# A change to a kernel

A Trainium2 kernel in raw Bass. Each change is traced through the code before it is run; then its result is given, and at the end why.

## The inputs

From the reference program:

~~~python
D_MODEL = 1024
BATCH = 1
SEQ = 256
DEPTH = 2
N_META = 16
EPS = 1e-6
SSD_D_INNER = 2 * D_MODEL
SSD_HEAD_DIM = 64
SSD_HEADS = SSD_D_INNER // SSD_HEAD_DIM
SSD_GROUPS = 8
SSD_HPG = SSD_HEADS // SSD_GROUPS
SSD_STATE = 128
SSD_CONV = 4
SSD_CHUNK = 128
SSD_CONV_DIM = SSD_D_INNER + 2 * SSD_GROUPS * SSD_STATE
SSD_IN_DIM = SSD_D_INNER + SSD_CONV_DIM + SSD_HEADS
MLA_HEADS = 16
MLA_NOPE = 64
MLA_ROPE = 32
MLA_V = 64
MLA_QK = MLA_NOPE + MLA_ROPE
MLA_Q_RANK = 384
MLA_KV_RANK = 256
MLA_IN_DIM = MLA_Q_RANK + MLA_KV_RANK + MLA_ROPE
ROPE_THETA = 10000.0
ATTN_BLOCK = 128
D_FF = 4 * D_MODEL
N_SSD_LAYERS = (DEPTH + 1) // 2
N_MLA_LAYERS = DEPTH // 2
N_MEM = 256
RMS_EPS = 1e-6
N_SUBNORMS = 6
ML_HEADS = 4
ML_QK_DIM = D_MODEL // 2 // ML_HEADS
ML_V_DIM = D_MODEL // ML_HEADS
ML_CHUNK = 64
ML_GATE_CAP = 15.0
ML_IN_WIDTH = 2 * ML_HEADS * ML_QK_DIM + 2 * D_MODEL + 2 * ML_HEADS
SB_HEADS = 16
SB_HEAD_DIM = D_MODEL // SB_HEADS
SB_BLOCK = 128
XA_HEADS = 4
def setup_inputs(seed=0):
    out = dict(first_inputs(seed))
    for name, value in second_inputs(seed + 1).items():
        if name != "x":
            out[name + "_2"] = value
    return out
def setup_inputs(seed=0):
    import zlib
    import numpy as np
    out = dict(_drawn_inputs(seed))
    spreads = {}
    factors = {'ssd_norm': 2.672,
     'mla_q_a_norm': 8.0,
     'mla_kv_a_norm': 8.0,
     'mla_q_norm': 8.0,
     'mla_k_norm': 8.0,
     'mem_norm_gain_2': 28.159,
     'ml_head_gain_2': 51.136,
     'norm_gains_2': 4.818}
    for name, (base, spread) in spreads.items():
        noise = np.random.default_rng([zlib.crc32(name.encode()), seed]).standard_normal(out[name].shape)
        drawn = base * np.exp(spread * noise) if base else spread * noise
        out[name] = __import__('jax').numpy.asarray(drawn.astype(out[name].dtype))
    for name, factor in factors.items():
        out[name] = (out[name] * factor).astype(out[name].dtype)
    return out
~~~

## The kernel

This version passes the check below. Parts that the changes do not touch are left out, as marked.

~~~python
from contextlib import ExitStack
import concourse.bass as bass
from concourse import mybir
ALU = mybir.AluOpType
ACT = mybir.ActivationFunctionType
AX = mybir.AxisListType
F32 = mybir.dt.float32
F32R = mybir.dt.float32r
T1 = 272
T2 = 256
NMETA = 16
TILES = [(0, 16), (16, 128), (144, 128)]
LATENT = (3, 4, 5, 0, 1, 2)
QUART = [(0, 6), (6, 6), (12, 5), (17, 5)]
# ... lines 15 to 17 left out
_at = 0
for _n, _w in [("eps", 1), ("one", 1), ("lnmix", 16), ("ones", 128), ("ident", 128), ("tri", 128), ("convw", 128),
# ... lines 20 to 26 stand in the diff
    _at += _w
NCOL = _at
NFIRST = COLS["ntge"][0]
KC = {
# ... lines 31 to 37 left out
NWS = 4
LEAD = 3
LEAD_LO = 2
def make_plan():
# ... lines 42 to 44 left out
    def mlp(l):
        up = [[(f"up{l}", 0, 8 * q + j) for j in range(8)] for q in range(4)]
        down = [[(f"down{l}", q, m) for m in range(8)] for q in range(4)]
# ... lines 48 to 55 stand in the diff
    def out(name, fill):
        return [(name, 0, m) for m in range(8)] + fill
# ... lines 58 to 69 left out
PLAN = make_plan()
AT = {b: i for i, b in enumerate(PLAN)}
# ... lines 72 to 89 left out
    def then_inc(self, sem, n):
        return self
class Queue:
    def __init__(self, eng):
        self.eng, self.seen, self.i, self.fed, self.tab, self.root = eng, {}, 0, 0, "", None
    def wait_ge(self, sem, n):
        if self.eng is None:
            return
        assert n >= 1, sem.name
        if self.seen.get(sem.name, 0) < n:
            self.seen[sem.name] = n
            self.eng.wait_ge(sem, n)
    def block(self, name, r, m):
        i = self.i
        assert PLAN[i] == (name, r, m), (PLAN[i], name, r, m)
        self.i += 1
        return i
    def matmul(self, o, l, r, start, stop, skip=False):
        return self.eng.matmul(o, l, r, start=start, stop=stop, skip_group_check=skip) if self.eng else Nothing()
    def transpose(self, o, i, ident):
        return self.eng.transpose(o, i, ident) if self.eng else Nothing()
    def activation(self, o, i, f, scale=1.0, bias=0.0, accum=None):
        if self.eng is None:
            return Nothing()
        if accum is None:
            return self.eng.activation(o, i, f, bias=bias, scale=scale)
        return self.eng.activation(o, i, f, bias=bias, scale=scale, accum_out=accum)
# ... lines 117 to 121 left out
    def tt(self, o, a, b, op):
        return self.eng.tensor_tensor(o, a, b, op) if self.eng else Nothing()
    def ts(self, o, a, s1, op0, s2=None, op1=None):
        if self.eng is None:
            return Nothing()
        if op1 is None:
            return self.eng.tensor_scalar(o, a, s1, None, op0)
        return self.eng.tensor_scalar(o, a, s1, s2, op0, op1)
    def stt(self, o, a, s, b, op0, op1):
        if self.eng is None:
            return Nothing()
        return self.eng.scalar_tensor_tensor(out=o, in0=a, scalar=s, in1=b, op0=op0, op1=op1)
    def copy(self, o, a):
        return self.eng.tensor_copy(o, a) if self.eng else Nothing()
    def recip(self, o, a):
        return self.eng.reciprocal(o, a) if self.eng else Nothing()
    def red(self, o, a, op, negate):
        return self.eng.tensor_reduce(o, a, AX.X, op, negate=negate) if self.eng else Nothing()
    def scan(self, o, a, b, v, op0, op1):
        return self.eng.tensor_tensor_scan(o, a, b, v, op0, op1) if self.eng else Nothing()
    def mset(self, o, v):
        return self.eng.memset(o, v) if self.eng else Nothing()
    def dma(self, o, i):
        return self.eng.dma_start(o, i) if self.eng else Nothing()
def bc(ap, n):
    return ap.unsqueeze(1).broadcast_to([ap.shape[0], n, ap.shape[1]])
def bl(ap, n):
    return ap.unsqueeze(2).broadcast_to([ap.shape[0], ap.shape[1], n])
def build_program(nc, cpack, xin, memin, W, out):
    with ExitStack() as ctx:
        def sb(name, shape, dt=F32):
            return ctx.enter_context(nc.sbuf_tensor(name, shape, dt))
        def sem(name):
            return ctx.enter_context(nc.semaphore(name))
        sigs = []
        def sig(name):
            sigs.append(Sig(sem(name)))
            return sigs[-1]
        cp = sb("cp", [128, NCOL])
        def cc(name, i=0, w=None, p0=0, p1=128):
            a, full = COLS[name]
            return cp[p0:p1, a + i:a + i + (full - i if w is None else w)]
# ... lines 164 to 166 left out
        ASH = sb("ASH", [128, 16, T1], F32R)
        ASL = sb("ASL", [128, 16, T1], F32R)
        RAW = sb("RAW", [128, NRAW, 1024])
        WH = sb("WH", [128, NWS, 1024], F32R)
        WL = sb("WL", [128, NWS, 1024], F32R)
        SCR = sb("SCR", [128, 16128])
        Rbuf = sb("Rbuf", [128, 6, T1])
        SQ = sb("SQ", [128, 8, T1])
        TMP = sb("TMP", [128, 8, T1])
        MX2 = sb("MX2", [128, 16])
        RM = sb("RM", [128, T2])
        banks = [ctx.enter_context(nc.psum_tensor(f"pb{i}", [128, 512], F32)) for i in range(8)]
        SUMS = banks[7]
        RST, RPO, RR2, RKV, RG0, RG1 = range(6)
        def row(n, T):
            return Rbuf[:, n, 0:T]
# ... lines 183 to 200 left out
        hi, lo = sig("w_high"), sig("w_low")
        use = sig("block_done")
        evd, eva = sig("evicted_dve"), sig("evicted_act")
        high, hn = sig("hn_high"), sig("hn_low")
        square, pair, summed = sig("square"), sig("pair_added"), sig("squares_summed")
        lnr, rough, nw, rms = sig("ln_of_sum"), sig("rms_rough"), sig("newton_step"), sig("rms_done")
        ah, al = sig("as_high"), sig("as_low")
# ... lines 208 to 217 left out
        def dve_split(q, i):
            while q.fed < min(i + LEAD_LO + 1, len(PLAN)):
                j = q.fed
                q.fed += 1
                n = KC[PLAN[j][0]] * 128
                q.wait_ge(*hi[j])
                q.tt(WL[:, j % NWS, 0:n], RAW[:, j % NRAW, 0:n], WH[:, j % NWS, 0:n].bitcast(F32),
                     ALU.subtract).then_inc(*lo(j))
        def load(q, j):
            name, r, m = PLAN[j]
            if j >= NRAW:
                q.wait_ge(*lo[j - NRAW])
            q.dma(RAW[:, j % NRAW, 0:KC[name] * 128], W[name][r, m]).then_inc(s_raw[j % NRAW], 16)
        def bank_of(i):
            name, r, m = PLAN[i]
            return banks[m // 2 % 2 if name == "wqb" else i % 3]
# ... lines 234 to 241 stand in the diff
            elif i >= 3:
                q.wait_ge(*(eva if PLAN[i - 3][0] in ("up0", "up1", "wk") else evd)[i - 3])
        def pe_block(q, name, r, m, T, xs):
# ... lines 245 to 253 stand in the diff
                q.wait_ge(*ready)
                q.matmul(o, wh, xh, k == 0, False)
                q.matmul(o, wh, xl, False, False)
# ... lines 257 to 259 left out
        def act_block(q, name, r, m, T):
            i = q.block(name, r, m)
            act_split(q, i)
            return i, bank_of(i)[:, 0:T]
        def dve_block(q, name, r, m, T):
            i = q.block(name, r, m)
            dve_split(q, i)
            return i, bank_of(i)[:, 0:T]
        def hn_chunks(key):
            T = NORMS[key][3]
            return [(HNH[:, c, 0:T], HNL[:, c, 0:T], hn[key, c]) for c in range(8)]
        def as_chunks(tag, c0, n, T, by=1):
            return [(ASH[:, c0 + c, 0:T], ASL[:, c0 + c, 0:T], al[tag, c // by]) for c in range(n)]
# ... lines 273 to 303 left out
        def act_table(q, key, r, T, D, free=None):
# ... lines 305 to 335 left out
        def act_part(q, tag, c, dst, src, free, *ready, scale=1.0):
            for w in ready:
                q.wait_ge(*w)
            if free:
                q.wait_ge(*free)
            q.activation(dst, src, ACT.Copy, scale).then_inc(*ah(tag, c))
        def dve_part(q, tag, c, dst, src, h):
            q.wait_ge(*ah[tag, c])
            q.tt(dst, src, h.bitcast(F32), ALU.subtract).then_inc(*al(tag, c))
# ... lines 345 to 364 left out
        ident, tap, tanh, silu = sig("conv_base"), sig("conv_tap"), sig("tanh"), sig("silu")
# ... lines 366 to 894 left out
        kpr = carve(2, T1)
        Kt = carve(16, T1)
        vtk = carve(2, 1024)
        vmt = carve(8, 128)
        Qt = carve(2, 512)
# ... lines 900 to 912 stand in the diff
        IDR = sb("IDR", [128, 128], F32R)
        CMR = sb("CMR", [128, 128], F32R)
        QSQ = SQ[:, 0:4, :].rearrange("p a b -> p (a b)")[:, 0:1024].rearrange("p (a b) -> p a b", b=512)
        SC = 96 ** -0.5
        maskr = sig("mask_rounded")
# ... lines 918 to 937 stand in the diff
        def pe_kv_roots(q):
            q.wait_ge(*rms["mla"])
            for c in range(2):
                q.wait_ge(*square["kv", c])
                t = q.matmul(SUMS[:, 0:T1], cc("ones"), SQ[:, 3 + c, 0:T1], c == 0, c == 1)
            t.then_inc(*summed("kv"))
            q.wait_ge(*ksq[0])
# ... lines 945 to 950 left out
        def pe_q_roots(q):
            q.wait_ge(*rms["col", "kv"])
            for n in range(2):
                for j in range(3):
                    q.wait_ge(*square["q", j])
                    t = q.matmul(banks[5][:, n:n + 1], SQ[:, 5 + j, QTILES[n]:QTILES[n] + 128], cc("i384"), j == 0, j == 2)
# ... lines 957 to 963 stand in the diff
        def pe_values(q):
            i0, i1 = q.block("wv", 0, 0), q.block("wv", 0, 1)
            for k in range(2):
                q.wait_ge(*al["meta", k])
                q.wait_ge(*lo[(i0, i1)[k]])
            for v in range(6):
# ... lines 970 to 973 left out
                for k, i in enumerate((i0, i1)):
# ... lines 975 to 979 left out
                    wh, wl = WH[:, i % NWS, 512 * f:512 * f + 512], WL[:, i % NWS, 512 * f:512 * f + 512]
# ... lines 981 to 985 left out
                if v < 5:
# ... lines 987 to 1030 stand in the diff
                q.wait_ge(*kw[h])
                if p:
                    q.wait_ge(*ex[h - 2])
                else:
                    q.wait_ge(*vev[5])
                for n, (c0, w) in enumerate(SEGS):
                    o = 256 * e + 128 * n
                    qry = Qt[:, p % 2, o:o + 128]
                    if e:
                        q.matmul(b[:, c0:c0 + w], qry, Kt[:, h, 0:w], n == 0, False, True)
# ... lines 1041 to 1064 stand in the diff
            for n in range(2):
                c = p_columns(1, n, -32)
                t = q.transpose(banks[6][0:32, 256 + 128 * n:384 + 128 * n], P[:, c:c + 32], cc("ident"))
            t.then_inc(*tp2(p))
        def pe_outputs(q, p):
            o = banks[7]
            if p:
                q.wait_ge(*al["o", p - 1])
            else:
# ... lines 1074 to 1096 stand in the diff
                pe_block(q, "mlain", 0, j, T1, xs)
                if n == 0:
                    pe_rest(q, "mla", T1)
                if n == 3:
                    pe_kv_roots(q)
# ... lines 1102 to 1132 stand in the diff
                     scale=cc("qan", j, 1) if j < 3 else cc("kvan", j - 3, 1))
# ... lines 1134 to 1140 left out
            q.activation(SQ[:, s, 0:T1], ql[:, j, :], ACT.Square).then_inc(*square(key, c))
        def act_columns(q, key, c0, n):
            q.wait_ge(*rcs[key])
# ... lines 1144 to 1153 stand in the diff
                    act_table(q, "mla", row(RST, T1), T1, 1024, r2[0])
                if j < 5:
                    act_lat(q, j)
                else:
                    q.wait_ge(*evd[AT["mlain", 0, 5]])
                    q.activation(kpr[64:96, 1, :], kpr[64:96, 0, :], ACT.Square).then_inc(*ksq(0))
                if n == 3:
                    act_table(q, "kv", row(RKV, T1), T1, 256)
# ... lines 1162 to 1219 stand in the diff
                act_norm(q, "mlp1", m, evd[i], use[AT["mlain", 0, 2]])
        def dve_low_lat(q, j):
            q.wait_ge(*ah["lat", j])
            q.stt(ASL[:, j, 0:T1], ql[:, j, :], cc("qan", j, 1) if j < 3 else cc("kvan", j - 3, 1),
                  ASH[:, j, 0:T1].bitcast(F32), ALU.mult, ALU.subtract).then_inc(*al("lat", j))
            if j > 2:
                q.wait_ge(*ah["meta", j - 3])
                q.stt(LML[:, j - 3, :].rearrange("p (a b) -> p a b", b=16),
# ... lines 1228 to 1245 stand in the diff
            n, f = divmod(v, 2)
            b = banks[VBANK[v]]
            q.wait_ge(*(vps[v] if v < 5 else use[AT["wv", 0, 1]]))
            q.wait_ge(*rms["col", "kv"])
            if n == 0:
                q.stt(vmt[0:32, 4 * f:4 * f + 4, :], b[0:32, :].rearrange("p (a b) -> p a b", b=128), RC[0:32, 2:3],
# ... lines 1252 to 1257 stand in the diff
            for n, j in enumerate(LATENT):
                i, b = dve_block(q, "mlain", 0, j, T1)
                if n == 0:
                    dve_newton(q, "mla", R, SUMS[:, 0:T1], 1024, rough["mla"])
                    q.wait_ge(*rms["mla"])
# ... lines 1263 to 1266 left out
                else:
                    q.tt(kpr[64:128, 0, :], b[64:128, :], R[64:128, :], ALU.mult).then_inc(*evd(i))
# ... lines 1269 to 1365 stand in the diff
                q.wait_ge(*xadd[0, 3, m])
                q.tt(X[:, m, NMETA:T1], X[:, m, NMETA:T1], b, ALU.add).then_inc(*evd(i))
# ... lines 1368 to 1375 stand in the diff
        Y = carve(8, T2)
# ... lines 1377 to 2281 left out
        block = ctx.enter_context(nc.Block())
# ... lines 2283 to 2297 left out
def kernel(**inputs):
# ... lines 2299 to 2357 left out
    def put(name, a, i=0, p0=0):
        c = COLS[name][0] + i
        C[p0:p0 + a.shape[0], c:c + a.shape[1]] = a
# ... lines 2361 to 2378 left out
    sel = np.zeros((128, 30), np.float32)
    sel[0:64, 14] = 1.0
    sel[64:128, 15] = 1.0
    put("sel2", sel)
    bdm = np.zeros((128, 128), np.float32)
# ... lines 2384 to 2389 stand in the diff
    ang = (np.arange(T1, dtype=np.float32)[:, None] * inv[None, :]).astype(np.float32)
    put("cs", np.concatenate([np.ones((64, T1), np.float32), np.cos(ang).T, np.cos(ang).T, -np.sin(ang).T,
# ... lines 2392 to 2432 left out
~~~

## The check

Each version is built for the chip and then run in the instruction-level simulator with its race detector on. The run must end, and the outputs must be finite and agree with the reference within bounds. A version can fail by a data race, a semaphore race, a deadlock, NaN or inf, wrong values, a read of memory that it has not written, or a refusal by the build. The simulator fills memory that was never written with NaN and refuses most reads of bytes that still belong to an earlier tile. The race detector takes semaphore waits and drains, with what follows from them, as order. Queue order serves between TensorE's matmuls and transposes, except in the row-tile case below; on another engine it does not order a compute instruction's write after an earlier compute instruction's read, whatever the distance. It also counts as data races, when nothing orders them, two engines on one PSUM bank and 32-partition quadrant, reads included; two matmuls from different row tiles of one tiling mode into one bank and quadrant; and two Pool instructions in which different Q7 cores both read or both write the same 16 partitions, the cores being counted from each operand's start partition. A wait on an engine's compute instruction covers its earlier compute instructions. Most reads of SBUF or PSUM bytes last written under another tensor's name are refused, padding included.

## Change 1, to the kernel above

~~~diff
--- before.py
+++ after.py
@@ -20,7 +20,7 @@
                ("convb", 32), ("dtb", 1), ("alog", 1), ("ssdd", 16), ("ssdn", 16), ("lnmlp", 16),
                ("ntge", 128), ("nones", 128),
                ("m384", 384), ("s384", 384), ("n384", 384), ("cmask", 128), ("sel2", 30), ("bdm", 128),
-               ("i384", 1), ("i256", 1), ("cs", 272), ("onerow", 256),
+               ("i384", 1), ("i256", 1), ("rsel", 16), ("cs", 272), ("onerow", 256),
                ("qan", 3), ("kvan", 2), ("qn", 1), ("kn", 1), ("kn1", 1), ("memn", 8), ("ng", 96), ("gatb", 1),
                ("hg", 8)]:
     COLS[_n] = (_at, _w)
@@ -48,8 +48,8 @@
         return up[0] + up[1] + down[0] + up[2] + down[1] + up[3] + down[2] + down[3]
     p += mlp(0)
     p += [("mlain", 0, j) for j in LATENT]
-    p += [("wk", 0, c) for c in range(8)] + [("wv", 0, k) for k in range(2)]
-    p += [("wqb", 0, h) for h in range(16)]
+    p += [("wk", 0, c) for c in range(8)] + [("wqb", 0, h) for h in range(2)] + [("wv", 0, k) for k in range(2)]
+    p += [("wqb", 0, h) for h in range(2, 16)]
     p += [("mlao", 0, m) for m in range(8)]
     p += mlp(1)
     xkv = [[(f"xkv{l}", 0, m) for m in range(16)] for l in range(2)]
@@ -234,8 +234,11 @@
         def pe_bank_free(q, i):
             name, r, m = PLAN[i]
             if name == "wqb":
-                if m % 2 == 0:
-                    q.wait_ge(*(qsq[m // 2 - 2] if m > 3 else eva[AT["wk", 0, 7]]))
+                if m > 3:
+                    if m % 2 == 0:
+                        q.wait_ge(*qsq[m // 2 - 2])
+                else:
+                    q.wait_ge(*eva[AT["wk", 0, 7]])
             elif name == "mlao" and m < 3:
                 q.wait_ge(*qsq[7])
                 q.wait_ge(*kw[15])
@@ -245,9 +248,11 @@
             i = q.block(name, r, m)
             pe_bank_free(q, i)
             q.wait_ge(*lo[i])
+            pe_chunks(q, i, T, xs, 0, KC[name])
+        def pe_chunks(q, i, T, xs, k0, k1):
             o = bank_of(i)[:, 0:T]
-            kc = KC[name]
-            for k in range(kc):
+            kc = KC[PLAN[i][0]]
+            for k in range(k0, k1):
                 xh, xl, ready = xs[k]
                 wh = WH[:, i % NWS, k * 128:(k + 1) * 128]
                 wl = WL[:, i % NWS, k * 128:(k + 1) * 128]
@@ -900,13 +905,12 @@
         RC = carve(8)
         RK = carve(2, T1)
         PP = carve(2, 832)
-        PT1 = carve(512)
-        PT2 = carve(512)
-        OTk = carve(256)
+        PT1 = carve(2, 512)
+        PT2 = carve(2, 512)
         MX = carve(2, 16)
         RH = carve(2, 12)
-        RKH = sb("RKH", [16, T1], F32R)
-        RKL = sb("RKL", [16, T1], F32R)
+        RKP = sb("RKP", [48, T1], F32R)
+        RSEL = sb("RSEL", [48, 16], F32R)
         LMH = sb("LMH", [128, 2, 32], F32R)
         LML = sb("LML", [128, 2, 32], F32R)
         SQM = sb("SQM", [128, 2, 128])
@@ -918,20 +922,19 @@
         rc, rcs = sig("latent_rms"), sig("latent_sums")
         kpe, kfill = sig("k_rope"), sig("k_rope_filled")
         ksq = sig("k_rope_squared")
-        kev, ksp = sig("k_evicted"), sig("k_summed")
-        rkd, rka = sig("k_root_dve"), sig("k_root_act")
+        ksp = sig("k_summed")
+        rkz, rkd, rka = sig("k_root_cleared"), sig("k_root_dve"), sig("k_root_act")
         vps, vev = sig("v_ps"), sig("v_evicted")
         qd, qsq = sig("q_roped"), sig("q_squared")
         csum, qss, lnq, rq, rh = sig("q_sums"), sig("q_ss"), sig("q_ln"), sig("q_rough"), sig("q_root")
         bk, kw = sig("k_root_ps"), sig("k_weighed")
         score, mxd, mbd, ex = sig("scores"), sig("row_max"), sig("max_scaled"), sig("p_exp")
-        tp1, tp2, pt1, pt2 = sig("p_tps"), sig("p_tps_rest"), sig("p_copied"), sig("p_copied_rest")
-        pv, rsd, on, ot = sig("pv_ps"), sig("sum_recip"), sig("o_normed"), sig("o_transposed")
+        rsd, nrm = sig("sum_recip"), sig("p_normed")
+        tp1, tp2, pt1, pt2, ptm = sig("p_tps"), sig("p_tps_rest"), sig("p_copied"), sig("p_copied_rest"), sig("p_copied_meta")
+        pv = sig("pv_ps")
         QTILES = (16, 144)
-        SEGS = ((0, 144), (144, 272))
+        SEGS = ((272, 144), (0, 272))
         VBANK = (3, 4, 6, 3, 4, 6)
-        def pairs(t):
-            return [p if 0 <= p < 8 else None for p in (t, t - 1, t - 2, t - 3)]
         def p_columns(e, n, k0):
             w = SEGS[n][1]
             return 288 * n + w * e + 16 * e + k0
@@ -957,7 +960,7 @@
             t.then_inc(*rcs("q"))
         def pe_ksum(q, c):
             if c == 0:
-                q.wait_ge(*rms["kv"])
+                q.wait_ge(*kpe["inverse"])
             q.wait_ge(*eva[AT["wk", 0, c]])
             t = q.matmul(SUMS[0:16, 0:T1], cc("sel2", 14 - 2 * c, 16), SQ[:, c % 3, 0:T1], c == 0, c == 7)
             t.then_inc(*ksp(c))
@@ -987,44 +990,44 @@
                     t.then_inc(*vps(v))
                 else:
                     t.then_inc(*use(i1))
-        def pe_queries(q, p):
-            for e in range(2):
-                name, r, m = "wqb", 0, 2 * p + e
-                i = q.block(name, r, m)
-                pe_bank_free(q, i)
-                q.wait_ge(*lo[i])
-                o = bank_of(i)[:, 256 * e:256 * e + 256]
-                for k in range(3):
-                    wh = WH[:, i % NWS, k * 128:(k + 1) * 128]
-                    wl = WL[:, i % NWS, k * 128:(k + 1) * 128]
-                    q.wait_ge(*al["lat", k])
-                    q.matmul(o, wh, ASH[:, k, NMETA:T1], k == 0, False)
-                    q.matmul(o, wh, ASL[:, k, NMETA:T1], False, False)
-                    t = q.matmul(o, wl, ASH[:, k, NMETA:T1], False, k == 2)
-                t.then_inc(*use(i))
+                if v == 3:
+                    pe_key_root(q, 0)
+        def pe_query(q, h):
+            i = q.block("wqb", 0, h)
+            pe_bank_free(q, i)
+            q.wait_ge(*lo[i])
+            o = bank_of(i)[:, h % 2 * 256:h % 2 * 256 + 256]
+            for k in range(3):
+                wh = WH[:, i % NWS, k * 128:(k + 1) * 128]
+                wl = WL[:, i % NWS, k * 128:(k + 1) * 128]
+                q.wait_ge(*al["lat", k])
+                q.matmul(o, wh, ASH[:, k, NMETA:T1], k == 0, False)
+                q.matmul(o, wh, ASL[:, k, NMETA:T1], False, False)
+                t = q.matmul(o, wl, ASH[:, k, NMETA:T1], False, k == 2)
+            t.then_inc(*use(i))
         def pe_query_sums(q, p):
             q.wait_ge(*qsq[p])
             if p:
-                q.wait_ge(*kw[2 * p - 1])
+                q.wait_ge(*ex[2 * p - 2])
             else:
-                q.wait_ge(*eva[AT["wk", 0, 7]])
+                q.wait_ge(*vev[3])
             for e in range(2):
                 for n in range(2):
                     c = 2 * e + n
-                    t = q.matmul(banks[2][:, 300 + c:301 + c],
+                    t = q.matmul(banks[3][:, 500 + c:501 + c],
                                  QSQ[0:96, p % 2, 256 * e + 128 * n:256 * e + 128 * n + 128], cc("ones", 0, 1, 0, 96),
                                  True, True)
             t.then_inc(*csum(p))
         def pe_key_root(q, h):
-            if h % 2 == 0:
-                q.wait_ge(*qss[h // 2])
+            if h:
+                q.wait_ge(*kw[h - 1])
             else:
-                q.wait_ge(*kw[h - 1])
-            q.wait_ge(*rkd["low"])
-            sel = IDR[0:16, h:h + 1].broadcast_to([16, 128])
-            q.matmul(banks[2][:, 0:T1], sel, RKH[0:16, :], True, False)
-            q.matmul(banks[2][:, 0:T1], sel, RKL[0:16, :], False, True).then_inc(*bk(h))
+                q.wait_ge(*eva[AT["wk", 0, 7]])
+                q.wait_ge(*rkd["low"])
+            q.matmul(banks[2][:, 0:T1], RSEL[:, h:h + 1].broadcast_to([48, 128]), RKP[:, :], True, True).then_inc(*bk(h))
         def pe_scores(q, p):
+            q.wait_ge(*qd[p])
+            q.wait_ge(*qss[p])
             for e in range(2):
                 h = 2 * p + e
                 b = banks[3 + e]
@@ -1041,24 +1044,26 @@
                     else:
                         q.matmul(b[:, c0:c0 + w - 16], qry, Kt[:, h, 16:w], n == 0, False, True)
                         q.matmul(b[:, c0 + w - 16:c0 + w], qry, Kt[:, h, 0:16], False, False, True)
-                for n, (c0, w) in enumerate(SEGS):
-                    c1 = c0 + w - 16 * (1 - e)
-                    t = q.matmul(b[:, c1 - 128:c1], IDR[:, :], CMR[:, :], False, True, True)
-                t.then_inc(*score(h))
+                c1 = 128 + 16 * e
+                d = b[:, c1:c1 + 288].rearrange("p (a k) -> p a k", a=2)[:, :, 0:128]
+                q.matmul(d, IDR[:, :], bc(CMR[:, :], 2), False, True, True).then_inc(*score(h))
         def pe_transposed(q, p):
             P = PP[:, p % 2, :]
+            q.wait_ge(*nrm[p])
             if p:
                 q.wait_ge(*pt1[p - 1])
             else:
                 q.wait_ge(*rkd["ss"])
             for e in range(2):
-                q.wait_ge(*ex[2 * p + e])
-                for n, (c0, w) in enumerate(SEGS):
+                for n in range(2):
                     c = p_columns(e, n, 0)
                     t = q.transpose(banks[5][:, 256 * e + 128 * n:256 * e + 128 * n + 128], P[:, c:c + 128], cc("ident"))
             t.then_inc(*tp1(p))
+        def pe_transposed_rest(q, p):
+            P = PP[:, p % 2, :]
             if p:
                 q.wait_ge(*pt2[p - 1])
+                q.wait_ge(*ptm[p - 1])
             for e in range(2):
                 c = p_columns(e, 1, 128)
                 q.transpose(banks[6][:, 128 * e:128 * e + 128], P[:, c:c + 128], cc("ident"))
@@ -1074,23 +1079,18 @@
                 q.wait_ge(*rkd["sums"])
             q.wait_ge(*pt1[p])
             q.wait_ge(*pt2[p])
+            q.wait_ge(*ptm[p])
             q.wait_ge(*vev[5])
-            for n in range(2):
-                q.matmul(o[:, 128 * n:128 * n + 128], PT2[0:32, 256 + 128 * n:384 + 128 * n], vmt[0:32, p, :], True, False,
-                         True)
-                for e in range(2):
-                    vc = 128 * p + 64 * e
-                    ov = o[:, 128 * n + 64 * e:128 * n + 64 * e + 64]
-                    t = q.matmul(ov, PT1[:, 256 * e + 128 * n:256 * e + 128 * n + 128], vtk[:, 0, vc:vc + 64], False, n == 0,
-                                 True)
-                    if n:
-                        t = q.matmul(ov, PT2[:, 128 * e:128 * e + 128], vtk[:, 1, vc:vc + 64], False, True, True)
+            q.matmul(o[:, 0:256], vmt[0:32, p, :], PT2[0:32, p % 2, 256:512], True, False, True)
+            for e in range(2):
+                vc = 128 * p + 64 * e
+                q.matmul(o[64 * e:64 * e + 64, 0:256], vtk[:, 0, vc:vc + 64], PT1[:, p % 2, 256 * e:256 * e + 256], False,
+                         False, True)
+            for e in range(2):
+                vc = 128 * p + 64 * e
+                t = q.matmul(o[64 * e:64 * e + 64, 128:256], vtk[:, 1, vc:vc + 64], PT2[:, p % 2, 128 * e:128 * e + 128],
+                             False, True, True)
             t.then_inc(*pv(p))
-        def pe_out_transposed(q, p):
-            q.wait_ge(*on[p])
-            for n in range(2):
-                t = q.transpose(banks[7][:, 256 + 128 * n:384 + 128 * n], OTk[:, 128 * n:128 * n + 128], cc("ident"))
-            t.then_inc(*ot(p))
         def pe_mla(q):
             xs = hn_chunks("mla")
             for n, j in enumerate(LATENT):
@@ -1102,31 +1102,57 @@
             lx = as_chunks("lat", 0, 5, T1)
             for c in range(8):
                 pe_block(q, "wk", 0, c, T1, lx[3:5])
-                if c == 0:
+                if c == 4:
                     pe_q_roots(q)
-                else:
+                if c:
                     pe_ksum(q, c - 1)
+            pe_query(q, 0)
             pe_ksum(q, 7)
+            pe_query(q, 1)
             pe_values(q)
-            for t in range(11):
-                new, sc, pr, out = pairs(t)
-                if new is not None:
-                    pe_queries(q, new)
-                if out is not None:
-                    pe_out_transposed(q, out)
-                if pr is not None:
-                    pe_transposed(q, pr)
-                if sc is not None:
-                    pe_scores(q, sc)
-                if new is not None:
-                    pe_query_sums(q, new)
-                    pe_key_root(q, 2 * new)
-                if pr is not None:
-                    pe_outputs(q, pr)
-                if new is not None:
-                    pe_key_root(q, 2 * new + 1)
-            for m in range(8):
-                pe_block(q, "mlao", 0, m, T2, as_chunks("o", 8, 8, T2))
+            pe_query_sums(q, 0)
+            pe_key_root(q, 1)
+            for t in range(8):
+                pe_scores(q, t)
+                if t < 7:
+                    pe_query(q, 2 * t + 2)
+                if t:
+                    pe_transposed(q, t - 1)
+                if t < 7:
+                    pe_query(q, 2 * t + 3)
+                if t:
+                    pe_transposed_rest(q, t - 1)
+                if t < 7:
+                    pe_key_root(q, 2 * t + 2)
+                if t > 1:
+                    pe_outputs(q, t - 2)
+                if t < 7:
+                    pe_query_sums(q, t + 1)
+                    pe_key_root(q, 2 * t + 3)
+            ox = as_chunks("o", 8, 8, T2)
+            first = []
+            for m in range(3):
+                first.append(q.block("mlao", 0, m))
+            def part(m, k0, k1):
+                if k0 == 0:
+                    pe_bank_free(q, first[m])
+                    q.wait_ge(*lo[first[m]])
+                pe_chunks(q, first[m], T2, ox, k0, k1)
+            part(0, 0, 5)
+            pe_outputs(q, 6)
+            part(1, 0, 5)
+            part(0, 5, 6)
+            pe_transposed(q, 7)
+            pe_transposed_rest(q, 7)
+            part(1, 5, 6)
+            part(2, 0, 6)
+            pe_outputs(q, 7)
+            for m in range(3):
+                part(m, 6, 7)
+            for m in range(3):
+                part(m, 7, 8)
+            for m in range(3, 8):
+                pe_block(q, "mlao", 0, m, T2, ox)
                 pe_feed(q, "mlp1", m, T2, al["o", 7])
         def act_lat(q, j):
             act_part(q, "lat", j, ASH[:, j, 0:T1], ql[:, j, :], use[AT["down0", 2, 7]], evd[AT["mlain", 0, j]],
@@ -1144,10 +1170,41 @@
             q.activation(RC[:, c0:c0 + n], banks[5][:, c0:c0 + n], ACT.Ln, 1.0, cc("eps")).then_inc(*lnr("col", key))
             q.wait_ge(*lnr["col", key])
             q.activation(RC[:, c0:c0 + n], RC[:, c0:c0 + n], ACT.Exp, -0.5).then_inc(*rough("col", key))
+        def act_query_squares(q, p):
+            q.wait_ge(*qd[p])
+            if p > 1:
+                q.wait_ge(*csum[p - 2])
+            elif p == 0:
+                q.wait_ge(*ksp[7])
+            q.activation(QSQ[0:96, p % 2, :], banks[p % 2][0:96, :], ACT.Square).then_inc(*qsq(p))
+        def act_exp(q, p, e):
+            P, M, r = PP[:, p % 2, :], MX[:, p % 2, :], RH[:, p % 2, :]
+            q.wait_ge(*mbd[p, e])
+            if p > 1:
+                q.wait_ge(*tp2[p - 2])
+            for n, (c0, w) in enumerate(SEGS):
+                c = 2 * e + n
+                o = 288 * n + w * e
+                a = q.activation(P[:, o:o + w], banks[3 + e][:, c0:c0 + w], ACT.Exp, r[:, 8 + c:9 + c], M[:, 4 + c:5 + c],
+                                 M[:, 8 + c:9 + c])
+            a.then_inc(*ex(2 * p + e))
+        def act_transposed(q, p):
+            q.wait_ge(*tp1[p])
+            if p > 1:
+                q.wait_ge(*pv[p - 2])
+            q.activation(PT1[:, p % 2, :], banks[5][:, :], ACT.Copy).then_inc(*pt1(p))
+        def act_transposed_meta(q, p):
+            q.wait_ge(*tp2[p])
+            if p > 1:
+                q.wait_ge(*pv[p - 2])
+            q.activation(PT2[0:32, p % 2, 256:512], banks[6][0:32, 256:512], ACT.Copy).then_inc(*ptm(p))
+        def act_out(q, p):
+            act_part(q, "o", p, ASH[:, 8 + p, 0:T2], banks[7][:, 0:256], use[AT["down0", 3, 7]], pv[p])
         def act_mla(q):
             q.table(LOGS)
             q.activation(IDR[:, :], cc("ident"), ACT.Copy).then_inc(*maskr("ident"))
             q.activation(CMR[:, :], cc("cmask"), ACT.Copy).then_inc(*maskr("mask"))
+            q.activation(RSEL[:, :], cc("rsel", 0, 16, 0, 48), ACT.Copy).then_inc(*maskr("selectors"))
             for n, j in enumerate(LATENT):
                 act_block(q, "mlain", 0, j, T1)
                 if n == 0:
@@ -1162,58 +1219,50 @@
                     act_columns(q, "kv", 2, 3)
             for c in range(8):
                 i, b = act_block(q, "wk", 0, c, T1)
-                if c == 0:
+                if c == 5:
                     act_columns(q, "q", 0, 2)
-                q.wait_ge(*kev[2 * c + 1])
+                q.wait_ge(*evd[i])
+                q.activation(Kt[0:64, 2 * c + 1, :], b[64:128, :], ACT.Copy)
                 if c > 2:
                     q.wait_ge(*ksp[c - 3])
                 q.activation(SQ[:, c % 3, 0:T1], b, ACT.Square).then_inc(*eva(i))
+            for e in range(2):
+                act_block(q, "wqb", 0, e, T2)
             act_block(q, "wv", 0, 0, 512)
             q.wait_ge(*rkd["ss"])
             q.activation(RK[0:16, 0, :], RK[0:16, 1, :], ACT.Ln, 1.0 / 96, cc("eps", 0, 1, 0, 16)).then_inc(*lnr("rk"))
             q.wait_ge(*lnr["rk"])
             q.activation(RK[0:16, 0, :], RK[0:16, 0, :], ACT.Exp, -0.5).then_inc(*rough("rk"))
-            q.wait_ge(*rms["rk"])
-            q.activation(RKH[0:16, :], RK[0:16, 0, :], ACT.Copy).then_inc(*rka("high"))
+            act_query_squares(q, 0)
+            q.wait_ge(*rkd["times_kv"])
+            q.wait_ge(*rkz[0])
+            q.activation(RKP[0:16, :], RK[0:16, 1, :], ACT.Copy).then_inc(*rka("high"))
             act_block(q, "wv", 0, 1, 512)
-            for t in range(11):
-                new, sc, pr, out = pairs(t)
-                if new is not None:
-                    for e in range(2):
-                        act_block(q, "wqb", 0, 2 * new + e, T2)
-                if out is not None:
-                    act_part(q, "o", out, ASH[:, 8 + out, 0:T2], banks[7][:, 256:512], use[AT["down0", 3, 7]], ot[out])
-                if new is not None:
-                    q.wait_ge(*qd[new])
-                    if new > 1:
-                        q.wait_ge(*csum[new - 2])
-                    q.activation(QSQ[0:96, new % 2, :], banks[new % 2][0:96, :], ACT.Square).then_inc(*qsq(new))
-                if pr is not None:
-                    q.wait_ge(*tp1[pr])
-                    if pr:
-                        q.wait_ge(*pv[pr - 1])
-                    q.activation(PT1[:, :], banks[5][:, :], ACT.Copy).then_inc(*pt1(pr))
-                    q.wait_ge(*tp2[pr])
-                    q.activation(PT2[:, 0:256], banks[6][:, 0:256], ACT.Copy)
-                    q.activation(PT2[0:32, 256:512], banks[6][0:32, 256:512], ACT.Copy).then_inc(*pt2(pr))
-                if sc is not None:
-                    P, M, r = PP[:, sc % 2, :], MX[:, sc % 2, :], RH[:, sc % 2, :]
-                    q.wait_ge(*mbd[sc])
-                    if sc > 1:
-                        q.wait_ge(*tp2[sc - 2])
-                    for e in range(2):
-                        for n, (c0, w) in enumerate(SEGS):
-                            c = 2 * e + n
-                            o = 288 * n + w * e
-                            a = q.activation(P[:, o:o + w], banks[3 + e][:, c0:c0 + w], ACT.Exp, r[:, 8 + c:9 + c],
-                                             M[:, 4 + c:5 + c], M[:, 8 + c:9 + c])
-                        a.then_inc(*ex(2 * sc + e))
-                if new is not None:
-                    r = RH[:, new % 2, :]
-                    q.wait_ge(*qss[new])
-                    q.activation(r[:, 4:8], r[:, 0:4], ACT.Ln, 1.0 / 96, cc("eps")).then_inc(*lnq(new))
-                    q.wait_ge(*lnq[new])
-                    q.activation(r[:, 4:8], r[:, 4:8], ACT.Exp, -0.5).then_inc(*rq(new))
+            for t in range(8):
+                r = RH[:, t % 2, :]
+                q.wait_ge(*qss[t])
+                q.activation(r[:, 4:8], r[:, 0:4], ACT.Ln, 1.0 / 96, cc("eps")).then_inc(*lnq(t))
+                q.wait_ge(*lnq[t])
+                q.activation(r[:, 4:8], r[:, 4:8], ACT.Exp, -0.5).then_inc(*rq(t))
+                if t > 2:
+                    act_out(q, t - 3)
+                if t < 7:
+                    act_block(q, "wqb", 0, 2 * t + 2, T2)
+                act_exp(q, t, 0)
+                if t:
+                    act_transposed(q, t - 1)
+                if t < 7:
+                    act_query_squares(q, t + 1)
+                act_exp(q, t, 1)
+                if t:
+                    act_transposed_meta(q, t - 1)
+                if t < 7:
+                    act_block(q, "wqb", 0, 2 * t + 3, T2)
+            act_out(q, 5)
+            act_out(q, 6)
+            act_transposed(q, 7)
+            act_transposed_meta(q, 7)
+            act_out(q, 7)
             q.table(LOGS)
             for m in range(8):
                 i, b = act_block(q, "mlao", 0, m, T2)
@@ -1228,18 +1277,28 @@
                       ql[:, j, 0:16].unsqueeze(1).broadcast_to([128, 2, 16]), cc("kvan", j - 3, 1),
                       LMH[:, j - 3, :].bitcast(F32).rearrange("p (a b) -> p a b", b=16), ALU.mult,
                       ALU.subtract).then_inc(*al("meta", j - 3))
-        def dve_rope_keys(q):
+        def dve_rope_keys(q, k):
             v = TMP[64:96, 0, 0:T1]
-            q.wait_ge(*ksq[0])
-            q.ts(kpr[64:128, 0, :], kpr[64:128, 0, :], cc("kn", 0, 1, 64, 128), ALU.mult).then_inc(*kpe("gain"))
-            q.wait_ge(*kpe["gain"])
-            q.tt(v, kpr[96:128, 0, :], cc("cs", 0, T1, 96, 128), ALU.mult).then_inc(*kpe("sin"))
-            q.tt(kpr[64:96, 0, :], kpr[64:96, 0, :], cc("cs", 0, T1, 64, 96), ALU.mult).then_inc(*kpe("cos"))
-            q.wait_ge(*kpe["cos"])
-            q.wait_ge(*rcs["kv"])
-            q.tt(kpr[64:96, 1, :], kpr[64:96, 0, :], v, ALU.add).then_inc(*kpe("turned"))
-            q.wait_ge(*kpe["turned"])
-            q.copy(kpr[96:128, 1, :], kpr[64:96, 1, :]).then_inc(*kpe("twice"))
+            w = TMP[64:128, 1, 0:T1]
+            if k == 0:
+                q.wait_ge(*rms["kv"])
+                q.stt(w, SUMS[64:128, 0:T1], 256 * 1e-6, row(RKV, T1)[64:128, :], ALU.add, ALU.mult).then_inc(*kpe("inverse"))
+                q.wait_ge(*ksq[0])
+                q.ts(kpr[64:128, 0, :], kpr[64:128, 0, :], cc("kn", 0, 1, 64, 128), ALU.mult).then_inc(*kpe("gain"))
+            elif k == 1:
+                q.wait_ge(*kpe["gain"])
+                q.tt(v, kpr[96:128, 0, :], cc("cs", 0, T1, 96, 128), ALU.mult).then_inc(*kpe("sin"))
+                q.tt(kpr[64:96, 0, :], kpr[64:96, 0, :], cc("cs", 0, T1, 64, 96), ALU.mult).then_inc(*kpe("cos"))
+            elif k == 2:
+                q.wait_ge(*kpe["cos"])
+                q.wait_ge(*rcs["kv"])
+                q.tt(kpr[64:96, 1, :], kpr[64:96, 0, :], v, ALU.add).then_inc(*kpe("turned"))
+                q.wait_ge(*kpe["turned"])
+                q.copy(kpr[96:128, 1, :], kpr[64:96, 1, :]).then_inc(*kpe("twice"))
+            elif k == 3:
+                q.wait_ge(*kpe["twice"])
+                q.wait_ge(*kpe["inverse"])
+                q.stt(kpr[64:128, 1, :], kpr[64:128, 1, :], 1.0 / 256, w, ALU.mult, ALU.mult).then_inc(*kpe("scaled"))
         def dve_columns(q, key, c0, n):
             dve_newton(q, ("col", key), RC[:, c0:c0 + n], banks[5][:, c0:c0 + n], 1, rough["col", key])
         def dve_value(q, v):
@@ -1252,6 +1311,53 @@
                       bc(cc("bdm", 0, 128, 0, 32), 4), ALU.mult, ALU.mult).then_inc(*vev(v))
             else:
                 q.ts(vtk[:, n - 1, 512 * f:512 * f + 512], b[:, :], RC[:, 2 + n:3 + n], ALU.mult).then_inc(*vev(v))
+        def dve_query(q, p):
+            q.wait_ge(*use[AT["wqb", 0, 2 * p + 1]])
+            if p > 1:
+                q.wait_ge(*score[2 * p - 3])
+            q.stt(Qt[:, p % 2, :].rearrange("p (e t) -> p e t", e=2),
+                  banks[p % 2][:, :].rearrange("p (e t) -> p e t", e=2), cc("qn"), bc(cc("cs", NMETA, T2), 2),
+                  ALU.mult, ALU.mult).then_inc(*qd(p))
+        def dve_weigh_key(q, h):
+            q.wait_ge(*kfill[h // 2])
+            q.wait_ge(*bk[h])
+            q.stt(Kt[:, h, :], Kt[:, h, :], cc("kn1"), banks[2][:, 0:T1], ALU.mult, ALU.mult).then_inc(*kw(h))
+        def dve_root(q, p):
+            r = RH[:, p % 2, :]
+            q.wait_ge(*csum[p])
+            q.wait_ge(*rc["squared"])
+            if p > 1:
+                q.wait_ge(*ex[2 * p - 3])
+                q.wait_ge(*mbd[p - 2, 1])
+            q.tt(r[:, 0:4].rearrange("p (e n) -> p e n", n=2),
+                 banks[3][:, 500:504].rearrange("p (e n) -> p e n", n=2), bc(RC[:, 5:7], 2), ALU.mult).then_inc(*qss(p))
+            dve_newton(q, ("q", p), r[:, 4:8], r[:, 0:4], 96, rq[p])
+            q.wait_ge(*rms["q", p])
+            q.stt(r[:, 8:12].rearrange("p (e n) -> p e n", n=2), r[:, 4:8].rearrange("p (e n) -> p e n", n=2), SC,
+                  bc(RC[:, 0:2], 2), ALU.mult, ALU.mult).then_inc(*rh(p))
+        def dve_max(q, p, e):
+            M, r = MX[:, p % 2, :], RH[:, p % 2, :]
+            if p > 1:
+                q.wait_ge(*rsd[p - 2])
+            q.wait_ge(*score[2 * p + e])
+            for n, (c0, w) in enumerate(SEGS):
+                q.red(M[:, 2 * e + n:2 * e + n + 1], banks[3 + e][:, c0:c0 + w], ALU.max, True).then_inc(*mxd(p, e, n))
+            q.wait_ge(*mxd[p, e, 1])
+            q.wait_ge(*rh[p])
+            q.tt(M[:, 4 + 2 * e:6 + 2 * e], M[:, 2 * e:2 * e + 2], r[:, 8 + 2 * e:10 + 2 * e], ALU.mult).then_inc(*mbd(p, e))
+        def dve_transposed(q, p):
+            q.wait_ge(*tp2[p])
+            if p > 1:
+                q.wait_ge(*pv[p - 2])
+            q.copy(PT2[:, p % 2, 0:256], banks[6][:, 0:256]).then_inc(*pt2(p))
+        def dve_recip(q, p):
+            M = MX[:, p % 2, :]
+            q.wait_ge(*ex[2 * p + 1])
+            if p > 1:
+                q.wait_ge(*nrm[p - 2])
+            q.recip(M[:, 12:16], M[:, 8:12]).then_inc(*rsd(p))
+        def dve_out(q, p):
+            dve_part(q, "o", p, ASL[:, 8 + p, 0:T2], banks[7][:, 0:256], ASH[:, 8 + p, 0:T2])
         def dve_mla(q):
             dve_norm(q, "mla", 7)
             R = row(RST, T1)
@@ -1269,97 +1375,63 @@
                 if n == 4:
                     dve_newton(q, "kv", row(RKV, T1), SUMS[:, 0:T1], 256, rough["kv"])
                     dve_columns(q, "kv", 2, 3)
-            dve_rope_keys(q)
+            kv16 = row(RKV, T1)[0:16, :]
             for c in range(8):
                 i, b = dve_block(q, "wk", 0, c, T1)
-                if c == 0:
+                q.wait_ge(*use[i])
+                q.copy(Kt[0:64, 2 * c, :], b[0:64, :]).then_inc(*evd(i))
+                dve_rope_keys(q, c)
+                if c == 5:
                     dve_columns(q, "q", 0, 2)
                     q.wait_ge(*rms["col", "q"])
                     q.tt(RC[:, 5:7], RC[:, 0:2], RC[:, 0:2], ALU.mult).then_inc(*rc("squared"))
-                q.wait_ge(*use[i])
-                q.wait_ge(*rms["kv"])
-                for e in range(2):
-                    q.tt(Kt[0:64, 2 * c + e, :], b[64 * e:64 * e + 64, :], row(RKV, T1)[64 * e:64 * e + 64, :],
-                         ALU.mult).then_inc(*kev(2 * c + e))
-            for k in range(2):
-                dve_block(q, "wv", 0, k, 512)
-            kv16 = row(RKV, T1)[0:16, :]
-            q.tt(RK[0:16, 1, :], kv16, kv16, ALU.mult).then_inc(*rkd("kv_squared"))
+                if c == 4:
+                    q.tt(RK[0:16, 1, :], kv16, kv16, ALU.mult).then_inc(*rkd("kv_squared"))
+            for e in range(2):
+                dve_block(q, "wqb", 0, e, T2)
             q.wait_ge(*rkd["kv_squared"])
             q.wait_ge(*ksp[7])
             q.tt(RK[0:16, 1, :], RK[0:16, 1, :], SUMS[0:16, 0:T1], ALU.mult).then_inc(*rkd("sums"))
             q.wait_ge(*rkd["sums"])
             q.tt(RK[0:16, 1, :], RK[0:16, 1, :], banks[5][0:16, 16:16 + T1], ALU.add).then_inc(*rkd("ss"))
+            dve_block(q, "wv", 0, 0, 512)
+            dve_query(q, 0)
+            dve_newton(q, "rk", RK[0:16, 0, :], RK[0:16, 1, :], 96, rough["rk"])
+            q.wait_ge(*rms["rk"])
+            q.tt(RK[0:16, 1, :], RK[0:16, 0, :], kv16, ALU.mult).then_inc(*rkd("times_kv"))
+            dve_block(q, "wv", 0, 1, 512)
             dve_value(q, 0)
-            dve_newton(q, "rk", RK[0:16, 0, :], RK[0:16, 1, :], 96, rough["rk"])
-            dve_value(q, 1)
             q.wait_ge(*rka["high"])
-            q.tt(RKL[0:16, :], RK[0:16, 0, :], RKH[0:16, :].bitcast(F32), ALU.subtract).then_inc(*rkd("low"))
-            for v in range(2, 6):
+            q.tt(RKP[32:48, :], RK[0:16, 1, :], RKP[0:16, :].bitcast(F32), ALU.subtract).then_inc(*rkd("low"))
+            for v in range(1, 4):
                 dve_value(q, v)
-            for t in range(11):
-                new, sc, pr, out = pairs(t)
-                if new is not None:
-                    for e in range(2):
-                        i, b = dve_block(q, "wqb", 0, 2 * new + e, T2)
-                if sc is not None:
-                    r = RH[:, sc % 2, :]
-                    dve_newton(q, ("q", sc), r[:, 4:8], r[:, 0:4], 96, rq[sc])
-                    q.wait_ge(*rms["q", sc])
-                    q.stt(r[:, 8:12].rearrange("p (e n) -> p e n", n=2), r[:, 4:8].rearrange("p (e n) -> p e n", n=2), SC,
-                          bc(RC[:, 0:2], 2), ALU.mult, ALU.mult).then_inc(*rh(sc))
-                if new is not None:
-                    q.wait_ge(*use[i])
-                    if new > 1:
-                        q.wait_ge(*score[2 * new - 3])
-                    q.stt(Qt[:, new % 2, :].rearrange("p (e t) -> p e t", e=2),
-                          banks[new % 2][:, :].rearrange("p (e t) -> p e t", e=2), cc("qn"), bc(cc("cs", NMETA, T2), 2),
-                          ALU.mult, ALU.mult).then_inc(*qd(new))
-                if out is not None:
-                    dve_part(q, "o", out, ASL[:, 8 + out, 0:T2], banks[7][:, 256:512], ASH[:, 8 + out, 0:T2])
-                if sc is not None:
-                    M, r = MX[:, sc % 2, :], RH[:, sc % 2, :]
-                    if sc > 1:
-                        q.wait_ge(*rsd[sc - 2])
-                    for e in range(2):
-                        q.wait_ge(*score[2 * sc + e])
-                        for n, (c0, w) in enumerate(SEGS):
-                            q.red(M[:, 2 * e + n:2 * e + n + 1], banks[3 + e][:, c0:c0 + w], ALU.max,
-                                  True).then_inc(*mxd(sc, e, n))
-                    q.wait_ge(*mxd[sc, 1, 1])
-                    q.wait_ge(*rh[sc])
-                    q.tt(M[:, 4:8], M[:, 0:4], r[:, 8:12], ALU.mult).then_inc(*mbd(sc))
-                if new is not None:
-                    r = RH[:, new % 2, :]
-                    q.wait_ge(*csum[new])
-                    q.wait_ge(*rc["squared"])
-                    if new > 1:
-                        q.wait_ge(*ex[2 * new - 3])
-                        q.wait_ge(*mbd[new - 2])
-                    q.tt(r[:, 0:4].rearrange("p (e n) -> p e n", n=2),
-                         banks[2][:, 300:304].rearrange("p (e n) -> p e n", n=2), bc(RC[:, 5:7], 2),
-                         ALU.mult).then_inc(*qss(new))
-                    if new == 0:
-                        q.wait_ge(*kfill[0])
-                    h = 2 * new
-                    q.wait_ge(*bk[h])
-                    q.stt(Kt[:, h, :], Kt[:, h, :], cc("kn1"), banks[2][:, 0:T1], ALU.mult, ALU.mult).then_inc(*kw(h))
-                if pr is not None:
-                    M = MX[:, pr % 2, :]
-                    q.wait_ge(*ex[2 * pr + 1])
-                    q.recip(M[:, 12:16], M[:, 8:12]).then_inc(*rsd(pr))
-                    q.wait_ge(*rsd[pr])
-                    q.wait_ge(*pv[pr])
-                    if pr:
-                        q.wait_ge(*ot[pr - 1])
-                    q.tt(OTk[:, :].rearrange("p (n e v) -> p n e v", n=2, e=2),
-                         banks[7][:, 0:256].rearrange("p (n e v) -> p n e v", n=2, e=2),
-                         M[:, 12:16].rearrange("p (e n) -> p n e", n=2).unsqueeze(3).broadcast_to([128, 2, 2, 64]),
-                         ALU.mult).then_inc(*on(pr))
-                if new is not None:
-                    h = 2 * new + 1
-                    q.wait_ge(*bk[h])
-                    q.stt(Kt[:, h, :], Kt[:, h, :], cc("kn1"), banks[2][:, 0:T1], ALU.mult, ALU.mult).then_inc(*kw(h))
+            dve_weigh_key(q, 0)
+            for v in range(4, 6):
+                dve_value(q, v)
+            dve_weigh_key(q, 1)
+            for t in range(8):
+                dve_root(q, t)
+                if t > 2:
+                    dve_out(q, t - 3)
+                if t < 7:
+                    dve_block(q, "wqb", 0, 2 * t + 2, T2)
+                else:
+                    dve_split(q, AT["mlao", 0, 0])
+                for e in range(2):
+                    dve_max(q, t, e)
+                if t < 7:
+                    dve_query(q, t + 1)
+                if t:
+                    dve_transposed(q, t - 1)
+                if t < 7:
+                    dve_weigh_key(q, 2 * t + 2)
+                    dve_block(q, "wqb", 0, 2 * t + 3, T2)
+                    dve_weigh_key(q, 2 * t + 3)
+                dve_recip(q, t)
+            dve_out(q, 5)
+            dve_out(q, 6)
+            dve_transposed(q, 7)
+            dve_out(q, 7)
             for m in range(8):
                 i, b = dve_block(q, "mlao", 0, m, T2)
                 q.wait_ge(*use[i])
@@ -1368,8 +1440,19 @@
                 if m:
                     dve_norm(q, "mlp1", m - 1)
         def pool_mla(q):
-            q.wait_ge(*kpe["twice"])
-            q.copy(Kt[64:128, :, :], bc(kpr[64:128, 1, :], 16)).then_inc(*kfill(0))
+            q.mset(RKP[:, :].bitcast(F32), 0.0).then_inc(*rkz(0))
+            q.wait_ge(*kpe["scaled"])
+            for p in range(8):
+                q.copy(Kt[64:128, 2 * p:2 * p + 2, :], bc(kpr[64:128, 1, :], 2)).then_inc(*kfill(p))
+            q.wait_ge(*kfill[7])
+            for p in range(8):
+                P = PP[:, p % 2, :]
+                r = MX[:, p % 2, 12:16].rearrange("p (e n) -> p n e", n=2)
+                q.wait_ge(*rsd[p])
+                for n, (c0, w) in enumerate(SEGS):
+                    d = P[:, 288 * n:288 * n + 2 * w].rearrange("p (e k) -> p e k", e=2)
+                    t = q.tt(d, d, bl(r[:, n, :], w), ALU.mult)
+                t.then_inc(*nrm(p))
             for m in range(8):
                 pool_pair(q, "mlp1", m, T2)
         at[0] = 0
@@ -2384,6 +2467,10 @@
     bdm[0:16, 0:64] = 1.0
     bdm[16:32, 64:128] = 1.0
     put("bdm", bdm)
+    rsel = np.zeros((48, 16), np.float32)
+    rsel[0:16] = np.eye(16)
+    rsel[32:48] = np.eye(16)
+    put("rsel", rsel)
     put("i384", np.full((128, 1), 1.0 / 384, np.float32))
     put("i256", np.full((128, 1), 1.0 / 256, np.float32))
     inv = (1.0 / (np.float32(10000.0) ** (np.arange(0, 32, 2, dtype=np.float32) / np.float32(32)))).astype(np.float32)
~~~

### Trace

1. Diff in order.
- `rsel` adds 16 constant columns to `cp`.
- The plan puts `wqb` 0 and 1 before `wv`.
- `pe_bank_free` tests odd heads 1 and 3 too; `pe_chunks` splits a block over k.
- PT1 and PT2 are doubled, OTk is dropped; RKP [48, 272] and RSEL [48, 16] replace RKH and RKL.
- Signals `kev`, `rka` low, `on`, `ot` go; `rkz`, `nrm`, `ptm` come; SEGS becomes ((272,144),(0,272)).
- PE: query sums move to bank 3 columns 500:504, key roots use K=48, one masked matmul serves both segments, outputs land transposed in bank 7.
- ACT and DVE: the key eviction is shared, the loop is reordered, bank 6 is evicted by both engines.
- DVE: the rope keys are spread over c and scaled by the inverse kv root.
- Pool: clears RKP, fills Kt in pairs, normalises P in place.
- `mlao` blocks 0 to 2 are interleaved by k.

2. Space. PT1 and PT2 grow by 1024 columns and OTk frees 256, so carve grows 768. From `kpr` to `RH` the printed carves make 544+4352+2048+1024+1024+8+544+1664+1024+1024+32+24 = 13312 of 16128 columns; six latent rows would not exceed it. RKP and RSEL take less than RKH and RKL did.

3. Weight order. `dve_block("wqb", 2t+2)` feeds lows through plan index +2, so `wqb` 2t+3 and 2t+4 are ready before DVE waits `use[AT["wqb", 0, 2 * p + 1]]` in `dve_query(t+1)`. The ACT split is left out, but LEAD = 3 leaves its highs one block further. At t=7 `dve_split(q, AT["mlao", 0, 0])` feeds the lows through `mlao` 2. No cycle appears here.

4. Key eviction, c=0: DVE copies `b[0:64, :]` and increments evd; ACT waits `evd[i]`, copies `b[64:128, :]`, squares, increments eva. Two engines on one bank, but in sequence. Odd Kt rows carry no increment of their own; the later `eva(i)` covers them, PE waits `eva[AT["wk", 0, 7]]` before `bk`, and DVE waits `bk`. That closes the Kt read in `dve_weigh_key`.

5. Scale. `w = (SUMS + 256e-6) * RKV`, times 1/256, is the inverse of RKV. Then kw multiplies both halves by `RK * kv16`, so the rope half returns to its own scale. PE overwrites SUMS only after `kpe["inverse"]`. Arithmetic agrees.

6. RKP. Pool clears 48 rows, `rkz(0)` goes to ACT, ACT writes 0:16, DVE waits `rka["high"]` and writes 32:48, PE waits `rkd["low"]`. Rows 16:32 are zero and RSEL is zero there. The clear goes through `bitcast(F32)`; the Trainium skill does not say whether a builder objects, and no printed line shows it.

7. Pool cores. The copies on 64:128 start at core 0, while the 128-row multiplies give those rows to cores 4 to 7. Is there an overlap? `q.wait_ge(*kfill[7])` stands between them, so the order holds.

8. Scores. e=0: old masks at 272:400 and 128:256; the new view starts at 128 with step 144, giving 128:256 and 272:400. e=1: 144:272 and 288:416, the same as the old formula. Scores end at column 416, clear of 500:504. `pe_query_sums` waits `ex[2p-2]`, which follows the DVE maximum on bank 3; scores then wait `qss[p]`. The `first_mm` clears fall between finished groups.

9. Normalising. ACT writes P at `288 * n + w * e`; Pool views `288n : 288n + 2w` as (e, k), the same places. `rsd` follows `ex`, PE waits `nrm[p]`, and the rewrite of P waits `tp2[p-2]`. M columns 12:16 are rewritten after `nrm[p-2]`; columns 8:12 are rewritten by ACT after mbd, whose DVE stream waited `rsd[p-2]`. Ordered.

10. Bank 5: PE writes `tp1`, ACT alone copies it to PT1, and PE waits `pt1[p-1]`. Bank 7: ACT reads in `act_out` after `pv[p]`, DVE reads in `dve_part` after `ah`, and PE waits `al["o", p-1]`. Two readers, but chained.

11. Bank 6. PE writes columns 0:256 on all partitions and 256:512 on partitions 0:32, ending in `tp2(p)`. Readers:
`q.copy(PT2[:, p % 2, 0:256], banks[6][:, 0:256]).then_inc(*pt2(p))` on DVE, and
`q.activation(PT2[0:32, p % 2, 256:512], banks[6][0:32, 256:512], ACT.Copy).then_inc(*ptm(p))` on ACT.
Both touch bank 6, partitions 0:32. The removed code gave both reads to ACT; the split puts two engines there. Is either ordered after the other?

12. Waits for p=0, at t=1. DVE: `tp2[0]` only, since `p > 1` is false; before it stands `use` of `wqb` 5. ACT: `act_exp(q, 1, 1)` waits `mbd[1, 1]`, then meta waits `tp2[0]`. `mbd[1,1]` and `qd[2]` come from DVE instructions in front of `dve_transposed`, so they cover nothing of it. `pt2` and `ptm` are awaited only by PE, in `pe_transposed_rest` and `pe_outputs`. DVE's wait `tp2[0]` leads back through PE to ACT instructions before the meta copy. No path joins the two reads in either direction.

13. Middle trip p=3, t=4: each side adds `pv[1]`, again a PE signal, the same for both. Last trip p=7: DVE passes `dve_out(6)`, whose `ah["o", 6]` precedes ACT's `act_transposed(7)`, and ACT then waits `tp2[7]`; still no join. All eight trips leave the pair unordered, and the shared `tp2` can release both at once. The Trainium skill's PSUM page states that ScalarE and VectorE reads in one bank and quadrant collide even at disjoint columns, and that the chip does not arbitrate. The check counts such reads as a race.

14. Remaining places. Outputs: the meta matmul with start covers 128 x 256, then 64-partition column tiles accumulate where those bits are set; keys 128 to 255 go only to queries 128:256. Values agree. In the tail, `part(0, 5, 6)` needs `al["o", 5]`, which outputs(6) already waited for. Where `pe_chunks` increments `use` is left out; nothing rests on it.

15. Weighing. No cycle, value fault or unwritten read appears in the printed lines, and the F32 clear of RKP is only a possible build objection. The bank 6 reads by ACT and DVE have no order on any schedule, starting with p=0. The forecast is a data race there, as a PSUM bank conflict.

Verdict before the run: it fails with a data race (chance of passing: 6 in 100).

### Result

The version failed with a data race.

~~~text
PsumBankConflict: PSUM bank conflict (core 0): Activation READ(pb6) and the earlier DVE READ(pb6) both use PSUM bank 6, partitions 0-31, and nothing orders them: the earlier instruction is DVE instruction #777 and engine Activation is only synchronized with DVE instructions through #776.
Prior Instruction I-20616 : DVE TensorCopy wait:S[p_tps_rest]>=1 out=[dt.float32@SCR_set+13592:[[16128, 128], [1, 256]]] in=[dt.float32@pb6_set:[[512, 128], [1, 256]]]  update:S[p_copied_rest]++1
Current Instruction I-16732 : ACT Activation wait:S[p_tps_rest]>=1 out=[dt.float32@SCR_set+13848:[[16128, 32], [1, 256]]] in=[dt.float32@pb6_set+256:[[512, 32], [1, 256]], 0, 1, 0] func=ActivationFunctionType.Copy  update:S[p_copied_meta]++1
~~~

## Trying a fix

Steps 11 to 13 found this fault: DVE #777 updates `p_copied_rest`, while the ACT copy from `pb6_set+256` waits only for `p_tps_rest`, leaving ACT ordered through #776. A repair can join both reads; waiting for `pt2[p]` inside `act_transposed_meta` covers every trip.

~~~diff
--- before.py
+++ after.py
@@ -1196,4 +1196,5 @@
         def act_transposed_meta(q, p):
             q.wait_ge(*tp2[p])
+            q.wait_ge(*pt2[p])
             if p > 1:
                 q.wait_ge(*pv[p - 2])
~~~

ACT now reads bank 6 after the DVE copy in all eight trips. No cycle appears: everything before `dve_transposed(t - 1)` needs only ACT work ahead of the meta copy, and in the tail `act_out(6)` precedes it. The new wait takes no space and changes no value. The remaining risk is a fault in later trips or in the interleaved `mlao` blocks, which the first message could have hidden. Chance of passing: 85 in 100.

The patched version passed the check.

The run confirms that `q.wait_ge(*pt2[p])` ends the conflict and that no other fault stops the simulator check; the patched version was not run on a chip. The patch cures the fault: the two reads of bank 6 now have an order. It keeps the split between DVE and ACT. The two copies no longer overlap, and ACT now also waits for what DVE has queued before its copy. A wait for `ptm[p]` in `dve_transposed` would order the same two reads the other way; it was not run. That no cycle appears rests in part on the left-out body of `act_split`; the passing run settles it for the simulator.

## Why change 1 failed

The rule that decides the case is the check's: two engines on one PSUM bank and 32-partition quadrant must be ordered, reads included, whatever the columns. Before the change, ACT alone copied the transposed P out of bank 6, and PE waited for `pt2[p - 1]` before it wrote the bank again.

The result on a chip could be wrong: the Trainium skill's PSUM page reports `PSUM_COLLISION` and wrong data for such overlapping reads. This kernel's own overlap on a chip was not run.

The trace in hindsight. Steps 11 to 13 decided it.

Step 2 holds. Its 13312 counts from `kpr` to `RH` only, and it allows for latent rows before `kpr`. The message puts the first half of PT2 at column 13592, and the printed carves from `kpr` to PT1 make 12232, so 1360 columns stand before `kpr`, which is five rows of 272. The total is then 14672, below 16128.

Step 1 has a slip: it lists "`rka` low" among the signals that go. The printed code has no such key; `rka["high"]` and `rkd["low"]` stand before and after the change. Nothing in the forecast rests on it.

Step 8 has a slip: it calls 272:400 and 128:256 the old masks for e=0. Those are what the old formula gives with the new `SEGS`; with the old `SEGS` the masks stood at 0:128 and 272:400. The same holds for its e=1 comparison. The new view fits the new `SEGS`, so the forecast does not suffer.

Step 3 leaned on left-out lines for the ACT split. Step 14 says that nothing rests on where `pe_chunks` increments `use`, which is too strong: DVE's `q.wait_ge(*use[i])` in the `mlao` loop rests on it. The patched version keeps `pe_chunks` and the F32 clear of RKP from step 6, so the first doubt is settled for the simulator and the second for the build and simulator.

To carry over. When a change divides the accesses to one PSUM bank between two engines, reads included, check bank and 32-partition quadrant rather than columns, and look for a path of waits from one access to the other, direct or through other engines. A semaphore of a shared producer gives no such path.
